# A change to a kernel

A Trainium2 kernel in raw Bass. Each change is traced through the code before it is run; then its result is given, and at the end why.

## The inputs

From the reference program:

~~~python
D_MODEL = 1024
BATCH = 1
SEQ = 512
DEPTH = 2
CTX_LEN = 256
GRID_W = 64
N_MIXERS = 4
MLP_HIDDEN = 4 * D_MODEL
N_MOD = 6
NORM_EPS = 1e-6
NEG_INF = -1e30
ATTN_HEADS = 16
ATTN_KV_HEADS = 4
ATTN_GROUP = ATTN_HEADS // ATTN_KV_HEADS
HEAD_DIM = D_MODEL // ATTN_HEADS
WINDOW = 128
ATTN_BLOCK = 128
ROPE_BASE = 10000.0
ROPE_AXIS_DIM = HEAD_DIM // 2
ROPE_FREQS = ROPE_AXIS_DIM // 2
GLA_HEADS = 4
GLA_KEY_DIM = D_MODEL // 2
GLA_VAL_DIM = D_MODEL
GLA_DK = GLA_KEY_DIM // GLA_HEADS
GLA_DV = GLA_VAL_DIM // GLA_HEADS
GLA_GATE_RANK = 16
GLA_TAU = 16.0
SCAN_CHUNK = 64
RWKV_HEAD_SIZE = 64
RWKV_HEADS = D_MODEL // RWKV_HEAD_SIZE
RWKV_DECAY_RANK = 64
RWKV_AAA_RANK = 64
RWKV_GATE_RANK = 128
RWKV_LN_EPS = 64e-5
L2_EPS = 1e-12
HGRN_EXPAND = 128
HGRN_HEADS = D_MODEL // HGRN_EXPAND
HGRN_FORGET_DIM = HGRN_HEADS * HGRN_EXPAND
HGRN_IN_DIM = D_MODEL // HGRN_HEADS
N_ATTN_LAYERS = (DEPTH + 3) // N_MIXERS
N_GLA_LAYERS = (DEPTH + 2) // N_MIXERS
DEPTH_2 = 1
CHUNK = 64
def setup_inputs(seed=0):
    out = dict(first_inputs(seed))
    for name, value in second_inputs(seed + 1).items():
        if name != "x":
            out[name + "_2"] = value
    return out
def setup_inputs(seed=0):
    import zlib
    import numpy as np
    out = dict(_drawn_inputs(seed))
    spreads = {}
    factors = {'g_post_mix': 3.098,
     'g_pre_mlp': 3.933,
     'g_post_mlp': 3.417,
     'attn_sink': 8.0,
     'gla_g_norm': 5.267,
     'mix_norm_gain_2': 5.508,
     'b_gate_2': 8.0,
     'q_gain_2': 8.0,
     'k_gain_2': 8.0,
     'rel_bias_2': 7.785,
     'ssm_lambda_re_2': 188.592,
     'ssm_lambda_im_2': 10.226,
     'ssm_log_step_2': 3.302,
     'ssm_b_re_2': 23.326,
     'ssm_b_im_2': 21.641,
     'ssm_c_re_2': 23.464,
     'ssm_c_im_2': 23.508,
     'b_glu_2': 36.629,
     'group_bias_2': 64.0,
     'expert_bias_2': 64.0,
     'ffn_norm_gain_2': 8.0}
    for name, (base, spread) in spreads.items():
        noise = np.random.default_rng([zlib.crc32(name.encode()), seed]).standard_normal(out[name].shape)
        drawn = base * np.exp(spread * noise) if base else spread * noise
        out[name] = jnp.asarray(drawn.astype(out[name].dtype))
    for name, factor in factors.items():
        out[name] = (out[name] * factor).astype(out[name].dtype)
    return out
~~~

## The kernel

This version passes the check below. Parts that the changes do not touch are left out, as marked.

~~~python
from contextlib import ExitStack
import concourse.bass as bass
import numpy as np
from concourse import mybir
F32 = mybir.dt.float32
FR = mybir.dt.float32r
I32 = mybir.dt.int32
ALU = mybir.AluOpType
ACT = mybir.ActivationFunctionType
AX = mybir.AxisListType
P = 128
D = 1024
KT = D // P
LAT, CTX = 512, 256
# ... lines 15 to 23 left out
RING, WRING, BANKS = 4, 2, 4
# ... lines 25 to 28 left out
CELLS = 7
ERING = 8
ROUTE_STEPS = (12, 16, 25, 39, 58, 60)
# ... lines 32 to 51 left out
    def dense(name, col, which=0, row=0):
# ... lines 53 to 87 left out
        dense("gla_w_o", t * P)
    for i in range(MLP_STEPS):
        for t in range(KT):
            dense("w_mlp_in", (8 * i + t) * P, 1)
        for t in range(KT):
            dense("w_mlp_out", t * P, 1, i * D)
    for t in range(4):
        dense("w_in_2", 1536 + t * P)
    for half in range(2):
        for t in (2 * half, 2 * half + 1):
            dense("w_in_2", t * P)
            dense("w_in_2", 512 + t * P)
        for t in (2 * half, 2 * half + 1):
            dense("w_in_2", 1024 + t * P)
    for t in range(16):
        dense("w_in_2", 2048 + t * P)
    for t in range(2):
        dense("w_glu_2", 2 * t * P)
    for t in range(KT):
        dense("w_branch_2", t * P)
    for t in range(KT):
        dense("w_out_2", t * P)
    for g in range(EXPERT_GROUPS):
        for e in range(EXPERTS_PER):
            for name in ("w_e_gate_2", "w_e_up_2"):
                for t in range(2):
                    dense(name, t * P, EXPERTS_PER * g + e)
        for t in range(KT):
            dense("w_e_down_2", t * P, 0, g * D)
    return tiles
class At:
    def __init__(self, kinds):
        self.kinds = kinds
        self.u = self.d = self.n = 0
        self.it = None
        self.per = (0, 0, 0)
    def enter(self, it, u, d, n):
        self.it, self.per = it, (u, d, n)
    def leave(self, trips):
        self.u += (trips - 1) * self.per[0]
        self.d += (trips - 1) * self.per[1]
        self.n += (trips - 1) * self.per[2]
        self.it, self.per = None, (0, 0, 0)
    def next_dense(self):
        self.u += 1
        self.d += 1
        self.to_dense()
    def to_dense(self):
        while self.u < len(self.kinds) and not self.kinds[self.u]:
            self.u += 1
    def _times(self, static, per, mod):
        if self.it is None or per == 0:
            return static
        assert per % mod == 0
        return self.it * (per // mod) + static
    def tile(self, add=1):
        return self._times(self.u // RING + add, self.per[0], RING)
    def landed(self):
        if self.it is None:
            return 16 * (self.u // RING + 1)
        return self.it * (16 * (self.per[0] // RING)) + 16 * (self.u // RING + 1)
    def dense(self, add):
        return self._times(self.d + add, self.per[1], 1)
    def group(self, add=1):
        return self._times(self.n + add, self.per[2], 1)
    def bank_uses(self):
        return self._times(self.n // BANKS, self.per[2], BANKS)
def parts_of(tokens):
    return [(0, LAT, 0), (LAT, T, 1)] if tokens == T else [(0, LAT, 0)]
def halves_of(tokens):
    return [(0, LAT, 0), (LAT, T, 1)] if tokens == T else [(0, 256, 0), (256, 512, 0)]
def cuts_of(tokens):
    return [(0, 384), (384, 768)] if tokens == T else [(0, 512)]
def backbone_kernel(nc, a, out_d):
    ctx = ExitStack()
    kinds = [t[0] for t in schedule()]
    NRING = len(kinds) - EXPERT_GROUPS * GROUP_TILES
    RING_USES = [len(range(i, NRING, RING)) for i in range(RING)]
    DENSE_SPLITS = sum(kinds[:NRING])
    QUADS = []
# ... lines 168 to 173 stand in the diff
            if name not in sem_cache:
                sem_cache[name] = ctx.enter_context(nc.semaphore(name))
            return sem_cache[name]
        def sb(stack, name, shape, dt=F32):
            return stack.enter_context(nc.sbuf_tensor(name, shape, dt))
        X = sb(ctx, "X", [P, KT, T])
        with ExitStack() as s0:
            PT = sb(s0, "PT", [P, PT_RING, 512])
            QB = sb(s0, "QB", [P, 2, 4, P], FR)
            SPREAD = sb(s0, "SPREAD", [P, 4, P])
            RC = sb(s0, "RC", [P, 2, 2, P])
            RCT = sb(s0, "RCT", [64, 512])
            RCS = sb(s0, "RCS", [64, 16])
            OU = sb(s0, "OU", [P, 2, 2, P])
        with ExitStack() as s7:
            PAIRS = sb(s7, "PAIRS", [P, KT, T])
        with ExitStack() as s9:
            G = sb(s9, "G", [P, 2, CELLS, KT, P], FR)
            MW0 = sb(s9, "MW0", [P, 2, 4, TILE], FR)
            HT = sb(s9, "HT", [P, 2, KT, P], FR)
        HH = sb(ctx, "HH", [P, KT, T], FR)
        HL = sb(ctx, "HL", [P, KT, T], FR)
        with ExitStack() as s8:
            A2F = sb(s8, "A2F", [P, 2, KT, T])
        A2 = sb(ctx, "A2", [P, 2, KT, T], FR)
        AH, AL = A2[:, 0, :, :], A2[:, 1, :, :]
        with ExitStack() as s11:
            MRAW = sb(s11, "MRAW", [P, ERING, TILE])
        RAW = sb(ctx, "RAW", [P, RING, TILE])
        WH = sb(ctx, "WH", [P, WRING, TILE], FR)
        WL = sb(ctx, "WL", [P, WRING, TILE], FR)
        TQ = sb(ctx, "TQ", [P, 2, T])
        TR = sb(ctx, "TR", [P, T])
        VECS = sb(ctx, "VECS", [P, NVEC])
        ROWS = sb(ctx, "ROWS", [P, NROW])
        CONST = sb(ctx, "CONST", [P, 4 * P])
        MOD = sb(ctx, "MOD", [P, 96, 2])
        MODT = sb(ctx, "MODT", [P, 20, 2])
        AMP = sb(ctx, "AMP", [P, 4, KT, 2])
        GATE = sb(ctx, "GATE", [P, 4, KT, 2])
        EPSV = sb(ctx, "EPSV", [P, 1])
        QUARTER = sb(ctx, "QUARTER", [P, 2])
        SSMP = sb(ctx, "SSMP", [P, 13, 16])
        NIL = sb(ctx, "NIL", [P, 1])
        IDENT, ONES, SWAP, HALVES = (CONST[:, i * P:(i + 1) * P] for i in range(4))
        def s6_small():
            return (3 * KT * 20 + 14 * 16 + 64 + 8 + 8 + P + 16 + 16 + 24 + 32 + 8 + 8 + 8 + 40 + 40 + 32 + 80 + 24)
        def vec(name, i=0, n=1):
            at = VEC[name][0] + i
            return VECS[:, at:at + n]
        with ExitStack() as s1:
            KDH = sb(s1, "KDH", [P, KV_HEADS, T], FR)
            KDL = sb(s1, "KDL", [P, KV_HEADS, T], FR)
            VF = sb(s1, "VF", [P, T // P, KV_HEADS, 2 * HD])
            COND = sb(s1, "COND", [P, 2, D])
            MPROD = sb(s1, "MPROD", [P, D])
            COS = sb(s1, "COS", [P, LAT])
            SIN = sb(s1, "SIN", [P, LAT])
            BAND = sb(s1, "BAND", [P, 3 * P])
            BANDF = sb(s1, "BANDF", [P, 2, P], FR)
            IDF = sb(s1, "IDF", [P, P], FR)
            TOP = sb(s1, "TOP", [P, 2, GROUP])
            SHIFT = sb(s1, "SHIFT", [P, 2, GROUP], FR)
            SINKS = sb(s1, "SINKS", [P, GROUP, GROUP])
            PICK = sb(s1, "PICK", [P, P], FR)
            DELTA = sb(s1, "DELTA", [P, 2, GROUP, GROUP])
            NEGSINK = sb(s1, "NEGSINK", [P, KV_HEADS, GROUP])
            SINKD = sb(s1, "SINKD", [P, KV_HEADS, GROUP, GROUP])
            COLS = sb(s1, "COLS", [P, 2])
        with ExitStack() as s3:
            QT = sb(s3, "QT", [P, LAT])
            KEYS = sb(s3, "KEYS", [P, 2, T])
            VT = sb(s3, "VT", [P, T // P, GLA_DV])
            B = sb(s3, "B", [P, 2, T])
            BC = sb(s3, "BC", [P, T])
            QD = sb(s3, "QD", [P, 2, LAT])
            KI = sb(s3, "KI", [P, 2, LAT])
            KEF = sb(s3, "KEF", [P, 2, T])
            KE = sb(s3, "KE", [P, T // P, P])
            O = sb(s3, "O", [P, 2, LAT])
# ... lines 254 to 277 left out
        with ExitStack() as s6:
# ... lines 279 to 294 left out
            GSLOT = sb(s6, "GSLOT", [P, CELLS, 5])
            WEIGHT = sb(s6, "WEIGHT", [P, CELLS, 4])
            LOGIT = sb(s6, "LOGIT", [P, 4, 20])
            GATES5 = sb(s6, "GATES5", [P, 4, 5])
            SEL = sb(s6, "SEL", [P, 4, CELLS * P], FR)
            MW1 = sb(s6, "MW1", [P, 2, 4, TILE], FR)
        with ExitStack() as s12:
            BEFORE = sb(s12, "BEFORE", [P, s6_small()])
            SELT = sb(s12, "SELT", [P, CELLS, LAT], FR)
# ... lines 304 to 318 left out
        def UT(t):
            return X[:, 2 * t:2 * t + 2, LAT:T]
        def quarters(x):
            return x.rearrange("p (a n) -> p a n", n=256)
        def QUERIES(h):
            return X[:, 6:8, LAT:T] if h % 2 else quarters(QT[:, :])
        def VALUES(h, m):
            return X[:, m, LAT:T] if h % 2 else VT[:, m, :]
# ... lines 327 to 378 left out
        def gla_bank(*name):
            return DP[:, GLA_AT[name] % BANKS, :]
        def gla_made(e, *name):
            e.wait_ge(mm_done, GLA_AT[name] + 1)
        def gla_free(*name):
            return bank_free[GLA_AT[name] % BANKS]
        def gla_read(e, *name):
            e.wait_ge(gla_free(*name), GLA_AT[name] // BANKS + 1)
# ... lines 387 to 400 left out
        LOGITS = X[0:40, 0:2, LAT:T]
        DP = ctx.enter_context(nc.psum_tensor("DP", [P, BANKS, 512], F32))
        XP = ctx.enter_context(nc.psum_tensor("XP", [P, 4, 512], F32))
# ... lines 404 to 410 left out
        bank_free = [sem(f"bank_read{i}") for i in range(BANKS)]
# ... lines 412 to 433 left out
        ROUTE_LOGITS, ROUTE_GROUP, ROUTE_CELLS, ROUTE_EXPERT, ROUTE_GATES, ROUTE_SLOTS = ROUTE_STEPS
        GATHER_GROUPS = 32
        expert_landed = raw_full + [sem(f"expert_landed{i}") for i in range(RING, ERING)]
        def bank(at):
            return at.n % BANKS
        def wait_group(e, at):
            e.wait_ge(mm_done, at.group())
        def wait_read(e, at, back=0):
            e.wait_ge(bank_free[(at.n - back) % BANKS], at._times((at.n - back) // BANKS + 1, at.per[2], BANKS))
        def split_high(act, at, nxt):
# ... lines 444 to 446 left out
            if at is not None and at.n:
# ... lines 448 to 474 left out
        def group_begin(pe, at):
            if at.n >= BANKS:
                pe.wait_ge(bank_free[at.n % BANKS], at.bank_uses())
        def tile_begin(pe, at):
            pe.wait_ge(raw_done[at.u % RING], at.tile())
        def feature_group(pe, at, xh, xl, cut, ready=None, ks=range(KT), wk=0):
            w = at.d % WRING
            group_begin(pe, at)
            for i, k in enumerate(ks):
                if ready is not None:
# ... lines 485 to 496 left out
        def feature_tiles_by_k(pe, at, xh, xl, cuts, ready, tiles=1, also=None):
# ... lines 498 to 506 left out
            for k in range(KT):
                ready(pe, k)
                if also is not None:
# ... lines 510 to 530 left out
        def first_tiles(pe, at, nm, tokens, plan=((0, 0), (1, 0), (0, 1), (1, 1)), also=None):
# ... lines 532 to 540 left out
            for half, (a0, b0, s) in enumerate(halves_of(tokens)):
                for k in range(KT):
                    norm_wait(pe, nm, "low", KT * half + k + 1)
                    if also is not None:
# ... lines 545 to 552 left out
        def token_tiles(pe, at, tiles, n=1, xh=HH, xl=HL, first_done=None):
# ... lines 554 to 558 left out
            for m in range(tiles):
# ... lines 560 to 566 left out
                if m == 0 and first_done is not None:
# ... lines 568 to 669 left out
        def out_square(act, nm, tokens, k, half=None):
            a0, b0 = (0, tokens) if half is None else halves_of(tokens)[half][0:2]
# ... lines 672 to 674 left out
        def out_add(dve, nm, tokens, k, half=None):
            a0, b0 = (0, tokens) if half is None else halves_of(tokens)[half][0:2]
            n = k if half is None else KT - 2 + 2 * half + k - (KT - 2)
# ... lines 678 to 695 left out
        def out_terms(dve, nm, tokens, am, half, between=None):
            a0, b0, s = halves_of(tokens)[half]
            norm_wait(dve, nm, "rstd", 2 * half + 2)
            for k in range(KT + 1):
# ... lines 700 to 702 left out
                if k >= 1:
                    norm_wait(dve, nm, "term", KT * half + k)
                    dve.tensor_tensor(X[:, k - 1, a0:b0], X[:, k - 1, a0:b0], Y[:, k - 1, a0:b0], ALU.add
                                      ).then_inc(sem("norm_x"), 1)
                if between is not None:
                    between(k)
        def in_square(act, out, nm, tokens, half, k):
# ... lines 710 to 713 left out
            act.activation(TQ[:, k % 2, a0:b0], X[:, k, a0:b0], ACT.Square).then_inc(sem("norm_squared"), 1)
# ... lines 715 to 720 left out
        def in_scale(dve, nm, tokens, am, sh, half):
# ... lines 722 to 727 left out
            for k in range(KT):
                if k >= 2:
                    norm_wait(dve, nm, "low", KT * half + k - 1)
                dve.scalar_tensor_tensor(TQ[:, k % 2, a0:b0], X[:, k, a0:b0], am(k, s), TR[:, a0:b0], ALU.mult, ALU.mult
# ... lines 732 to 752 left out
        def after(name, per=1, base=0):
            return lambda e, k: e.wait_ge(sem(name), base + per * (k + 1))
        def Xk(tokens):
            return lambda k: X[:, k, 0:tokens]
# ... lines 757 to 776 left out
        def _(sp):
# ... lines 778 to 783 left out
            for k in range(KT):
                sp.dma_start(X[:, k, :], a["x"][:, k, :]).then_inc(sem(f"x_landed{k // 4}"), 16)
# ... lines 786 to 794 left out
            sp.wait_ge(sem("route"), ROUTE_CELLS)
            group_of = [sp.value_load(GROUP_OF[0:1, c:c + 1], min_val=0, max_val=EXPERT_GROUPS - 1) for c in range(CELLS)]
            for i in range(RING):
                sp.wait_ge(raw_done[i], RING_USES[i])
            for i, (c, kind) in enumerate(QUADS):
# ... lines 800 to 807 left out
            for k in range(KT):
                sp.wait_ge(sem("quad_read"), len(QUADS) + k + 1)
                sp.dma_start(out_d[:, k, :], X[:, k, 0:LAT]).then_inc(sem("stored"), 16)
            sp.wait_ge(sem("stored"), 16 * KT)
        @block.gpsimd
        def _(pool):
# ... lines 814 to 840 left out
            for c in range(CELLS):
                pool.tensor_scalar(SELT[:, c, :], DROW, SLOT[:, c:c + 1], None, ALU.is_equal).then_inc(sem("slots_picked"), 1)
        @block.tensor
        def _(pe):
# ... lines 845 to 928 left out
            for b in range(BANKS):
# ... lines 930 to 1023 left out
            def first_outputs(k):
                pe.wait_ge(sem("gla_low"), k + 1)
                for t in range(2):
                    last = three(pe, DP[:, (GLA_FIRST + len(GLA_AT) + t) % BANKS, :], WH[:, t, k * P:(k + 1) * P], WL[:, t, k * P:(k + 1) * P],
# ... lines 1028 to 1197 left out
            for b in range(BANKS):
# ... lines 1199 to 1260 left out
            def router_product(k):
# ... lines 1262 to 1265 left out
                if k == 0:
                    pe.matmul(XP[0:20, 0, :], RWHL[:, k, 0, :], AL[:, k, 0:LAT], start=False, stop=False)
                if k == KT - 1:
                    last.then_inc(sem("router_made"), 1)
            def token_turns(k):
                for h in range(2):
                    group_begin(pe, at)
                    for m in range(4):
                        last = pe.transpose(DP[:, bank(at), m * P:(m + 1) * P], (AH, AL)[h][:, k, m * P:(m + 1) * P].bitcast(F32), IDENT)
                    last.then_inc(mm_done, 1)
                    at.n += 1
            for t in range(KT):
                if t == 0:
                    feature_tiles_by_k(pe, at, HH, HL, c512, after("merged_low"))
                else:
                    feature_tile(pe, at, HH, HL, c512)
                if t >= 1:
                    if t == 1:
                        pe.wait_ge(sem("router_split"), 2)
                    router_product(t - 1)
            assert at.n == DENSE_GROUPS
            token_turns(0)
            router_product(KT - 1)
            norm_wait(pe, "ffn", "added", KT - 1)
            for m in range(4):
                last = pe.matmul(XP[:, 2, m:m + 1], TR[:, m * P:(m + 1) * P], ONES[:, 0:1], start=True, stop=True)
            last.then_inc(sem("norm_summed"), 1)
            pe.wait_ge(sem("router_split"), 3)
            for m in range(4):
                last = pe.transpose(XP[:, 0, m * 40:(m + 1) * 40], LOGITS[:, m // 2, m % 2 * P:m % 2 * P + P], IDENT[0:40, 0:40])
            last.then_inc(sem("router_made"), 1)
            token_turns(1)
            token_turns(2)
            pe.wait_ge(sem("route"), ROUTE_GROUP)
            pe.matmul(XP[:, 1, 0:16], TRI[:, :], RT[:, 3, 0:16], start=True, stop=True)
            pe.matmul(XP[:, 1, 16:32], ONES, RT[:, 3, 0:16], start=True, stop=True).then_inc(sem("router_made"), 1)
            for k in range(3, KT):
                token_turns(k)
            def slot_weights():
                pe.wait_ge(sem("tokens_selected"), 12)
                pe.matmul(XP[:, 2, :].rearrange("p (m n) -> p m n", n=P), ONES, DIAG, start=True, stop=True).then_inc(sem("router_made"), 1)
                pe.wait_ge(sem("route"), ROUTE_GATES)
                for c in range(CELLS):
                    for m in range(4):
                        last = pe.matmul(XP[:, 3, 10 * c:10 * c + 10], SEL[:, m, c * P:(c + 1) * P],
                                         GATE10[:, m, :, :].rearrange("p h e -> p (h e)"), start=(m == 0), stop=(m == 3))
                last.then_inc(sem("router_made"), 1)
            for b in range(BANKS):
                wait_read(pe, at, b + 1)
            pe.wait_ge(sem("tokens_selected"), 8)
            for o, k in enumerate(GATHER_ORDER):
                if o == 5:
                    slot_weights()
                for h in range(2):
                    for a0, b0 in ((0, LAT), (LAT, CELLS * P)):
                        group_begin(pe, at)
                        for m in range(4):
                            last = pe.matmul(DP[:, bank(at), 0:b0 - a0], HTOK(k, h)[:, m * P:(m + 1) * P], SEL[:, m, a0:b0],
                                             start=(m == 0), stop=(m == 3))
                        last.then_inc(mm_done, 1)
                        at.n += 1
            for b in range(BANKS):
                wait_read(pe, at, b + 1)
            def quad(i, c, kind):
                pe.wait_ge(sem("expert_taken"), 4 * i + 4)
                if i >= BANKS:
                    pe.wait_ge(sem("quad_read"), i - BANKS + 1)
                if kind >= 4:
                    pe.wait_ge(sem("turned_low"), 2 * c + 2)
                out = DP[:, i % BANKS, :].rearrange("p (a n) -> p a n", n=P)
                for k in range(KT):
                    xh, xl = (G[:, h, c, k, :] if kind < 4 else HT[:, h, k, :] for h in range(2))
                    wh, wl = (MW(i, h)[:, :, k * P:(k + 1) * P] for h in range(2))
                    last = three(pe, out, xh, xl, wh, wl, k == 0, k == KT - 1)
                last.then_inc(sem("quad_made"), 1)
            def turn(c):
                pe.wait_ge(sem("hidden_made"), 4 * c + 4)
                if c:
                    pe.wait_ge(sem("turned_low"), 2 * c)
                for f in range(KT):
# ... lines 1346 to 1355 stand in the diff
            pe.wait_ge(sem("quad_read"), len(QUADS))
# ... lines 1357 to 1365 stand in the diff
        def _(act):
            at, nxt = At(kinds), At(kinds)
            nxt.to_dense()
            act.wait_ge(loads, 16 * NLOADS)
            act.wait_ge(sem("cond_landed"), 16)
            for s in range(2):
                act.activation(SIG[:, s, :], COND[:, s, :], ACT.Sigmoid).then_inc(cond_done, 1)
            act.wait_ge(cond_done, 5)
            for s in range(2):
                act.activation(COND_TURNED[:, :, s], DPF[:, s * D:(s + 1) * D:P], ACT.Copy).then_inc(cond_done, 1)
            def mod_copied(j, t):
                act.wait_ge(sem("mod_turned"), j + 1)
                act.sem_inc(raw_done[t % RING], 1)
                if j >= 2:
                    act.wait_ge(sem("mod_product"), j - 1)
                for half in range(2):
                    act.activation(WT(j)[:, 512 * half:512 * half + 512], DP[:, 2 * (j % 2) + half, :], ACT.Copy).then_inc(sem("mod_copied"), 1)
            def mod_kept(j, t):
                act.wait_ge(sem("mod_product"), j + 1)
                act.activation(MODT[:, t, :], XP[:, 2 + j % 2, 0:2], ACT.Copy).then_inc(sem("mods_kept"), 1)
            for k in range(KT):
                if k < len(TURNED_MODS):
                    mod_copied(k, TURNED_MODS[k])
                act.wait_ge(sem(f"x_landed{k // 4}"), 64)
                norm_square(act, "pre0", Xk(T), T, k)
                if 0 < k <= len(TURNED_MODS):
                    mod_kept(k - 1, TURNED_MODS[k - 1])
            split_high(act, None, nxt)
            split_high(act, None, nxt)
            act.wait_ge(sem("eps_set"), 2)
            norm_rstd(act, "pre0", T)
            act.dma_start(COS[:, :], a["rope"][:, 0:LAT]).then_inc(rope_loads, 16)
            act.dma_start(SIN[:, :], a["rope"][:, LAT:2 * LAT]).then_inc(rope_loads, 16)
            act.dma_start(BAND[:, :], a["rope"][:, 2 * LAT:]).then_inc(rope_loads, 16)
            norm_high(act, "pre0", T, shift(0, 0))
            at.u = 16
            def copy_group(out, scale=1.0):
                wait_group(act, at)
                act.activation(out, DP[:, bank(at), 0:384] if out.shape[-1] == 384 else DP[:, bank(at), 0:out.shape[-1]],
                               ACT.Copy, scale=scale).then_inc(bank_free[bank(at)], 1)
                at.n += 1
            def copy_feature(r, scale):
                if r >= 2:
                    act.wait_ge(sem("rope_low"), rope_splits(r - 2))
                for c in range(2):
                    copy_group(TQ[:, r % 2, 384 * c:384 * c + 384], scale)
                at.u += 1
                at.d += 1
            def rope_high(r):
                act.wait_ge(sem("rope_done"), r + 1)
                if r >= 2:
                    for e in range(2):
                        act.activation(A2[64 * e:64 * e + 64, e, r - 2, :], TQ[64 * e:64 * e + 64, r % 2, :], ACT.Copy
                                       ).then_inc(sem("rope_high"), 1)
                else:
                    for e in range(2):
                        for half in range(2):
                            act.activation(KDH[64 * half:64 * half + 64, 2 * r + e, :], TQ[64 * e:64 * e + 64, r % 2, :],
                                           ACT.Copy).then_inc(sem("rope_high"), 1)
            act.wait_ge(rope_loads, 48)
            act.activation(IDF[:, :], IDENT, ACT.Copy).then_inc(sem("band_ready"), 1)
            act.activation(BANDF[:, :, :], BAND[:, :].rearrange("p (b n) -> p b n", n=P)[:, 0:3:2, :], ACT.Copy
                           ).then_inc(sem("band_ready"), 1)
            act.wait_ge(sem("sink_steps"), 2)
            for g in range(KV_HEADS):
                act.activation(KDL[64:P, g, :], ONES[64:P, 0:1].to_broadcast((64, T)), ACT.Copy, scale=COLS[64:P, 0:1]
                               ).then_inc(sem("band_ready"), 1)
            split_high_behind(act, at, nxt, 2)
            copy_feature(0, 1.0)
            split_high_behind(act, at, nxt, 2)
            copy_feature(1, 1.0)
            for r in range(2, 10):
                rope_high(r - 2)
                if r > 2:
                    split_high(act, at, nxt)
                copy_feature(r, QUERY)
            split_high(act, at, nxt)
            rope_high(8)
            for m in range(T // P):
                wait_group(act, at)
# ... lines 1446 to 1891 left out
            for t in range(KT):
# ... lines 1893 to 1897 left out
                act.activation(AH[:, t, 0:LAT], X[:, t, 0:LAT], ACT.Copy, scale=vec("ffn_gain", t)).then_inc(sem("norm_high"), 1)
                norm_square(act, "ffn", Xk(LAT), LAT, t)
                at.n, at.u, at.d = at.n + 1, at.u + 1, at.d + 1
            act.wait_ge(sem("router_made"), 1)
# ... lines 1902 to 1910 left out
                    act.wait_ge(sem("route"), ROUTE_LOGITS)
# ... lines 1912 to 1918 left out
            for o, k in enumerate(GATHER_ORDER):
                if o == 2:
                    act.wait_ge(sem("route"), ROUTE_EXPERT)
                    act.activation(RT[:, 6, 0:16], RT[:, 6, 0:16], ACT.Exp).then_inc(sem("route_exp"), 1)
                    act.preload_act_table(ACT.Silu)
                for h in range(2):
                    for a0, b0 in ((0, 4), (4, CELLS)):
                        wait_group(act, at)
                        act.activation(G[:, h, a0:b0, k, :], DP[:, bank(at), 0:P * (b0 - a0)].rearrange("p (c n) -> p c n", n=P),
# ... lines 1928 to 1930 left out
                if o == 5:
                    act.wait_ge(sem("router_made"), 4)
                    act.activation(DROW, XP[:, 2, :], ACT.Copy).then_inc(sem("route_exp"), 1)
            def quad_left(i, c, kind):
                act.wait_ge(sem("quad_made"), i + 1)
                if kind < 4:
# ... lines 1937 to 1939 left out
                    if n == 0:
                        act.wait_ge(sem("route"), ROUTE_SLOTS)
                    act.activation(SILU(n), DP[:, i % BANKS, 0:256], ACT.Silu, scale=GSLOT[:, c, 4:5]).then_inc(sem("expert_silu"), 1)
                else:
                    at_k = 4 * (kind - 4)
                    act.activation(G[:, 0, c, at_k:at_k + 4, :].rearrange("p k n -> p (k n)"), DP[:, i % BANKS, :], ACT.Copy
# ... lines 1946 to 1951 left out
            for i, (c, kind) in enumerate(QUADS):
                if i:
                    quad_left(i - 1, *QUADS[i - 1])
                if kind == 1 and c:
                    turned_high(c - 1)
                if kind == 4 and c == CELLS - 1:
                    turned_high(c)
                if 2 <= i + 1 < len(QUADS):
# ... lines 1960 to 1963 left out
        def _(dve):
# ... lines 1965 to 1967 left out
            def sink_constants():
# ... lines 1969 to 1972 left out
                dve.tensor_reduce(COLS[:, 0:1], IDENT[:, 64:68], AX.X, ALU.max).then_inc(sem("sink_steps"), 1)
# ... lines 1974 to 2059 left out
            def maxima(n, g, b, near):
                w, q = P * (len(near) + 2), n % 2
                for c in range(GROUP):
                    i = 4 * n + c
                    dve.wait_ge(sem("scored"), i + 1)
                    dve.tensor_reduce(TOP[:, q, c:c + 1], DPF[:, i % 2 * 1024 + 768 - w:i % 2 * 1024 + 768], AX.X, ALU.max
# ... lines 2066 to 2129 left out
            def boundary(out, nm, tokens, g, am, sh, y_add=None, between=None):
                for half, k in PAIR[0:2]:
                    if y_add is not None:
# ... lines 2133 to 2135 left out
                if y_add is not None:
                    y_add(KT - 2, 1)
                out_add(dve, out, tokens, KT - 2, 1)
                def last_half(k):
                    if k == 0 and y_add is not None:
# ... lines 2141 to 2147 left out
                if between is not None:
# ... lines 2149 to 2482 left out
            def maxima2(u):
# ... lines 2484 to 2495 left out
                dve.tensor_reduce(st[:, 0:2].unsqueeze(2), SS[:, u % 2, :, 0:w], AX.X, ALU.min).then_inc(sem("shift_ready2"), 1)
# ... lines 2497 to 2638 left out
            def add_to_x(t):
                dve.tensor_tensor(X[:, t, 0:LAT], DP[:, bank(at), :], X[:, t, 0:LAT], ALU.add
# ... lines 2641 to 2643 left out
                ins.then_inc(sem("route"), 1)
                steps[0] += 1
                dve.wait_ge(sem("route"), steps[0])
            for t in range(KT):
# ... lines 2648 to 2654 left out
                dve.scalar_tensor_tensor(AL[:, t, 0:LAT], X[:, t, 0:LAT], vec("ffn_gain", t), AH[:, t, 0:LAT].bitcast(F32),
# ... lines 2656 to 2676 left out
            def first_of(src, top, out):
                route(dve.tensor_tensor(r4(out), r4(src), over4(top), ALU.is_ge))
                route(dve.tensor_tensor(r4(out), r4(out), pref, ALU.mult))
                route(dve.tensor_reduce(r1(13), r4(out), AX.X, ALU.max))
                route(dve.tensor_tensor(r4(out), r4(out), over4(13), ALU.is_ge))
            dve.wait_ge(sem("router_made"), 2)
# ... lines 2683 to 2691 left out
            route(dve.tensor_reduce(r1(2), r4(0), AX.X, ALU.max))
# ... lines 2693 to 2697 left out
            dve.wait_ge(sem("router_made"), 3)
            route(dve.tensor_copy(COUNT[:, :, :].rearrange("p m g -> p (m g)"), XP[:, 1, 16:32]))
            route(dve.tensor_reduce(GROUPS.unsqueeze(2), COUNT[:, :, :].rearrange("p m g -> p g m"), AX.X, ALU.add))
            route(dve.tensor_tensor(ABOVE[:, 0:4, :], GROUPS.unsqueeze(2).to_broadcast((P, 4, 4)),
                                    IOTA[:, 0:LAT:P].unsqueeze(1).to_broadcast((P, 4, 4)), ALU.is_gt))
            route(dve.tensor_reduce(WHOLE.unsqueeze(2), ABOVE[:, 0:4, :], AX.X, ALU.add))
            route(dve.tensor_tensor_scan(UPTO, ONES[:, 0:4], WHOLE, 0.0, ALU.mult, ALU.add))
            route(dve.tensor_tensor(START, UPTO, WHOLE, ALU.subtract))
            route(dve.tensor_tensor(ABOVE[:, :, 0:3], IOTA[:, 0:8].unsqueeze(2).to_broadcast((P, 8, 3)),
                                    START[:, 1:4].unsqueeze(1).to_broadcast((P, 8, 3)), ALU.is_ge))
            route(dve.tensor_reduce(GROUPF[:, :].unsqueeze(2), ABOVE[:, :, 0:3], AX.X, ALU.add))
            route(dve.tensor_copy(GROUP_OF[:, :], GROUPF[:, :]))
            assert steps[0] == ROUTE_CELLS
            route(dve.tensor_scalar(OFF[:, 0, :], START, float(P), None, ALU.mult))
            for m in range(1, 4):
                route(dve.tensor_tensor(OFF[:, m, :], OFF[:, m - 1, :], COUNT[:, m - 1, :], ALU.add))
            route(dve.tensor_tensor(COUNT[:, :, :].rearrange("p m g -> p (m g)"), XP[:, 1, 0:16],
                                    OFF[:, :, :].rearrange("p m g -> p (m g)"), ALU.add))
            route(dve.tensor_tensor(COUNT[:, :, :], COUNT[:, :, :], r4(3), ALU.mult))
            route(dve.tensor_reduce(DEST.unsqueeze(2), COUNT[:, :, :], AX.X, ALU.add))
            route(dve.tensor_scalar(ROWAT, DEST, -float(LAT), None, ALU.add))
            for m in range(4):
                dve.tensor_scalar(SEL[:, m, 0:LAT], IOTA[:, :], DEST[:, m:m + 1], None, ALU.is_equal).then_inc(sem("tokens_selected"), 1)
                dve.tensor_scalar(SEL[:, m, LAT:CELLS * P], IOTA[:, 0:CELLS * P - LAT], ROWAT[:, m:m + 1], None, ALU.is_equal
                                  ).then_inc(sem("tokens_selected"), 1)
            for m in range(4):
                dve.tensor_scalar(DIAG[:, m, :], IDENT, DEST[:, m:m + 1], None, ALU.mult).then_inc(sem("tokens_selected"), 1)
            elg = EL[:, :, :].rearrange("p m (g e) -> p (m g) e", g=4)
            ohg = RT[:, 3, 0:16].unsqueeze(2).to_broadcast((P, 16, 4))
            route(dve.tensor_tensor(elg, elg, ohg, ALU.mult))
            el = EL[:, :, :].rearrange("p m (g e) -> p m g e", g=4)
            route(dve.tensor_tensor(r4(4), el[:, :, 0, :], el[:, :, 1, :], ALU.add))
            route(dve.tensor_tensor(r4(5), el[:, :, 2, :], el[:, :, 3, :], ALU.add))
            route(dve.tensor_tensor(r4(4), r4(4), r4(5), ALU.add))
            route(dve.tensor_reduce(r1(7), r4(4), AX.X, ALU.max))
            route(dve.tensor_tensor(r4(6), r4(4), over4(7), ALU.subtract))
            assert steps[0] == ROUTE_EXPERT
            first_of(4, 7, 8)
            route(dve.scalar_tensor_tensor(RT[:, 9, 0:16], RT[:, 8, 0:16], NEG, RT[:, 4, 0:16], ALU.mult, ALU.add))
            route(dve.tensor_reduce(r1(10), r4(9), AX.X, ALU.max))
            first_of(9, 10, 11)
            route(dve.tensor_tensor(r4(8), r4(8), r4(11), ALU.add))
            dve.wait_ge(sem("route_exp"), 2)
            route(dve.tensor_reduce(r1(2), r4(1), AX.X, ALU.add))
            route(dve.tensor_tensor(r4(6), r4(6), r4(8), ALU.mult))
            route(dve.tensor_reduce(r1(7), r4(6), AX.X, ALU.add))
            route(dve.tensor_tensor(r1(7), r1(7), r1(2), ALU.mult))
            route(dve.reciprocal(r1(10), r1(7)))
            route(dve.tensor_tensor(GATES5[:, :, 0:4], r4(6), over4(10), ALU.mult))
            route(dve.tensor_copy(GATE10[:, :, 0, :], GATES5[:, :, :]))
            route(dve.tensor_tensor(GATE10[:, :, 1, :], GATES5[:, :, :], GATE10[:, :, 0, :].bitcast(F32), ALU.subtract))
            assert steps[0] == ROUTE_GATES
            def expert_low(i, t):
                j = 4 * i + t
                dve.wait_ge(hi_done, DENSE_SPLITS + j + 1)
                dve.tensor_tensor(MW(i, 1)[:, t, :], MRAW[:, j % ERING, :], MW(i, 0)[:, t, :].bitcast(F32), ALU.subtract
                                  ).then_inc(sem("expert_taken"), 1)
            def quad_left(i, c, kind):
                if kind < 4:
                    n = 4 * c + kind
                    dve.wait_ge(sem("expert_silu"), n + 1)
                    if c and kind == 0:
                        dve.wait_ge(sem("hidden_turned"), 2 * c)
                    dve.scalar_tensor_tensor(HID[:, 256 * kind:256 * kind + 256], DP[:, i % BANKS, 256:512], WEIGHT[:, c, kind:kind + 1],
                                             SILU(n), ALU.mult, ALU.mult).then_inc(sem("hidden_made"), 1)
                    dve.sem_inc(sem("quad_read"), 1)
                else:
                    at_k = 4 * (kind - 4)
                    dve.wait_ge(sem("out_high"), 2 * c + kind - 3)
                    high, low = (G[:, h, c, at_k:at_k + 4, :].rearrange("p k n -> p (k n)") for h in range(2))
                    dve.tensor_tensor(low, DP[:, i % BANKS, :], high.bitcast(F32), ALU.subtract).then_inc(sem("quad_read"), 1)
            def turned_low(c):
                for half in range(2):
                    dve.wait_ge(sem("turned_high"), 2 * c + half + 1)
                    high, low = (HT[:, h, 4 * half:4 * half + 4, :].rearrange("p f n -> p (f n)") for h in range(2))
                    dve.tensor_tensor(low, XP[:, half, :], high.bitcast(F32), ALU.subtract).then_inc(sem("turned_low"), 1)
            for t in range(4):
                expert_low(0, t)
            dve.wait_ge(sem("router_made"), 5)
            route(dve.tensor_reduce(GSLOT[:, :, :], XP[:, 3, 0:10 * CELLS].rearrange("p (c h e) -> p c e h", h=2, e=5), AX.X, ALU.add))
            route(dve.tensor_tensor(WEIGHT[:, :, :], GSLOT[:, :, 0:4], GSLOT[:, :, 4:5].to_broadcast((P, CELLS, 4)), ALU.mult))
# ... lines 2779 to 2784 stand in the diff
                if kind == 1 and c:
                    turned_low(c - 1)
                if kind == 4 and c == CELLS - 1:
                    turned_low(c)
# ... lines 2789 to 2795 stand in the diff
def feature_major(v):
    return np.ascontiguousarray(v.reshape(-1, P).T)
def kernel(**inputs):
    import concourse.bacc as _bacc
    from concourse.bass_utils import run_bass_kernel_spmd as _run
    x = {k: np.ascontiguousarray(v) for k, v in inputs.items()}
    w = {
        "w_mod": x["w_mod"], "attn_w_qkv": x["attn_w_qkv"], "attn_w_o": x["attn_w_o"], "w_mlp_in": x["w_mlp_in"],
        "w_mlp_out": x["w_mlp_out"], "gla_w_in": x["gla_w_in"], "gla_w_o": x["gla_w_o"], "w_in_2": x["w_in_2"],
        "w_branch_2": x["w_branch_2"], "w_out_2": x["w_out_2"], "w_e_gate_2": x["w_e_gate_2"][0],
        "w_e_up_2": x["w_e_up_2"][0], "w_e_down_2": x["w_e_down_2"].reshape(1, -1, D),
    }
    tiles = schedule()
    stream = np.zeros((len(tiles), P, TILE), np.float32)
    for i, (_, name, which, row, col) in enumerate(tiles):
        if name == "w_glu_2":
            two = x[name][0][:, col:col + 2 * P].reshape(4, P, 2, P)
            stream[i] = two.transpose(1, 2, 0, 3).reshape(P, TILE)
        elif name == "w_mod":
            stream[i] = w[name][which, :, col:col + P].T
        else:
            stream[i] = w[name][which, row:row + D, col:col + P].reshape(KT, P, P).transpose(1, 0, 2).reshape(P, TILE)
    gla_bias = x["gla_gate_bias"][0].reshape(2, 4, P).transpose(2, 1, 0).reshape(P, 8)
    vec = np.concatenate([
        feature_major(x["b_mod"]), feature_major(x["g_pre_mix"]),
        feature_major(x["g_post_mix"]), feature_major(x["g_pre_mlp"]), feature_major(x["g_post_mlp"]), gla_bias,
        feature_major(x["gla_g_norm"]), feature_major(x["mix_norm_gain_2"]), feature_major(x["b_gate_2"]),
        np.tile(x["q_gain_2"][0], 2)[:, None], np.tile(x["k_gain_2"][0], 2)[:, None], feature_major(x["ssm_d_2"]),
        feature_major(x["b_glu_2"]), feature_major(x["ffn_norm_gain_2"]), feature_major(x["ssm_lambda_re_2"]),
        feature_major(x["ssm_lambda_im_2"]), feature_major(np.repeat(x["ssm_log_step_2"][0], HD)),
    ], axis=1)
    row = np.concatenate([x["attn_sink"][0], x["group_bias_2"][0], x["expert_bias_2"][0]])
    row = np.ascontiguousarray(np.broadcast_to(row[None], (P, NROW)))
    cond = np.ascontiguousarray(np.broadcast_to(np.stack([x["c"][0], x["c_ctx"]])[None], (P, 2, D)))
    i = np.arange(P)
    const = np.concatenate([np.eye(P), np.ones((P, P)), i[:, None] == (i ^ 16)[None], (i[:, None] // HD) == (i[None] // HD)],
                           axis=1).astype(np.float32)
    pos = np.arange(LAT)
    inv = np.float32(10000.0) ** (-np.arange(16, dtype=np.float32) * np.float32(2.0) / np.float32(32))
    r = i % HD
    where = np.where((r // 32 == 0)[:, None], (pos // HD)[None], (pos % HD)[None]).astype(np.float32)
    angle = where * inv[r % 16][:, None]
    sign = np.where(r % 32 < 16, -1.0, 1.0)[:, None]
    j = np.arange(3 * P)
    band = np.where(np.abs(j[None] - P - i[:, None]) <= P, 0.0, NEG)
    rope = np.concatenate([np.cos(angle), sign * np.sin(angle), band], axis=1).astype(np.float32)
    same = (i[:, None] // CHUNK) == (i[None] // CHUNK)
    causal = np.stack([same & (i[:, None] <= i[None]), same & (i[:, None] >= i[None])], axis=1).astype(np.float32)
    gla_down = np.zeros((P, KT, 64), np.float32)
    gla_up = np.zeros((64, 512), np.float32)
    for d in range(2):
        gla_down[:, :, 32 * d:32 * d + 16] = x["gla_w_gate_down"][0, d].reshape(KT, P, 16).transpose(1, 0, 2)
        gla_up[32 * d:32 * d + 16] = x["gla_w_gate_up"][0, d]
    c = np.arange(LAT)
    distance = np.clip(i[:, None] - c[None] + 384, -63, 256) + 63
    rel = x["rel_bias_2"][0][:, distance].reshape(4, 2, P, LAT).transpose(0, 2, 1, 3)
    ssm = np.zeros((16, P, 4, P), np.float32)
    for t in range(16):
        for g in range(2):
            group, at = 2 * t + g, 32 * (t % 4) + 16 * g
            states = slice(HD * g, HD * g + HD)
            for z, (b, cc) in enumerate([("ssm_b_re_2", "ssm_c_re_2"), ("ssm_b_im_2", "ssm_c_im_2")]):
                ssm[t, at:at + 16, z, states] = x[b][0, group].T
                ssm[t, states, 2 + z, at:at + 16] = x[cc][0, group].T
    router = np.concatenate([x["w_group_router_2"][0], x["w_expert_router_2"][0]], axis=1)
    select = np.zeros((P, 4, P), np.float32)
    for e in range(4):
        select[e, e] = 1.0
    both = np.concatenate([x["x"][0], x["ctx"][0]], axis=0)
    arrays = {
        "stream": stream, "cond": cond, "vec": np.ascontiguousarray(vec), "row": row, "const": const, "rope": rope,
        "causal": causal, "gla_down": gla_down.reshape(P, 512), "gla_up": gla_up,
        "rel": np.ascontiguousarray(rel), "ssm": ssm, "select": select,
        "iota": np.ascontiguousarray(np.broadcast_to(np.arange(LAT, dtype=np.float32)[None], (P, LAT))),
        "router": np.ascontiguousarray(router.reshape(KT, P, 20).transpose(1, 0, 2).reshape(P, KT * 20)),
        "x": np.ascontiguousarray(both.T.reshape(KT, P, T).transpose(1, 0, 2)),
    }
    nc = _bacc.Bacc("TRN2", target_bir_lowering=False, num_devices=1, dynamic_dma_scratch_size=1024)
    args = {name: nc.dram_tensor("in_" + name, v.shape, mybir.dt.from_np(v.dtype), kind="ExternalInput").ap()
            for name, v in arrays.items()}
# ... lines 2876 to 2879 left out
~~~

## The check

Each version is built for the chip and then run in the instruction-level simulator with its race detector on. The run must end, and the outputs must be finite and agree with the reference within bounds. A version can fail by a data race, a semaphore race, a deadlock, NaN or inf, wrong values, a read of memory that it has not written, or a refusal by the build. The simulator fills memory that was never written with NaN and refuses most reads of bytes that still belong to an earlier tile. The race detector takes semaphore waits and drains, with what follows from them, as order. Queue order serves between TensorE's matmuls and transposes, except in the row-tile case below; on another engine it does not order a compute instruction's write after an earlier compute instruction's read, whatever the distance. It also counts as data races, when nothing orders them, two engines on one PSUM bank and 32-partition quadrant, reads included; two matmuls from different row tiles of one tiling mode into one bank and quadrant; and two Pool instructions in which different Q7 cores both read or both write the same 16 partitions, the cores being counted from each operand's start partition. A wait on an engine's compute instruction covers its earlier compute instructions. Most reads of SBUF or PSUM bytes last written under another tensor's name are refused, padding included.

## Change 1, to the kernel above

~~~diff
--- before.py
+++ after.py
@@ -168,6 +168,10 @@
     for c in range(CELLS):
         QUADS += [(c, 0), (c, 1)] + [(c - 1, 4), (c - 1, 5)] * (c > 0) + [(c, 2), (c, 3)]
     QUADS += [(CELLS - 1, 4), (CELLS - 1, 5)]
+    EARLY = 4
+    EARLY_AT = [QUADS.index((EARLY - 1, 5)) + BANKS + 3 * k // 2 for k in range(KT)]
+    def early_product(i):
+        return EARLY_AT.index(i) if i in EARLY_AT else None
     with ctx:
         sem_cache = {}
         def sem(name):
@@ -1346,10 +1350,23 @@
                     last = pe.transpose(XP[:, f // 4, f % 4 * P:f % 4 * P + P], HID[:, f * P:(f + 1) * P], IDENT)
                     if f % 4 == 3:
                         last.then_inc(sem("hidden_turned"), 1)
+            def early_cells(k):
+                if k == 0:
+                    pe.wait_ge(sem("slots_picked"), EARLY)
+                    pe.wait_ge(sem("route"), ROUTE_SLOTS)
+                if k >= 2:
+                    pe.wait_ge(sem("tokens_selected"), 12 + k - 1)
+                for c in range(EARLY):
+                    for h in range(2):
+                        last = pe.matmul(XP[:, 2 + k % 2, :], G[:, h, c, k, :], SELT[:, c, :], start=(c == 0 and h == 0),
+                                         stop=(c == EARLY - 1 and h == 1))
+                last.then_inc(sem("router_made"), 1)
             for i, (c, kind) in enumerate(QUADS):
                 if kind == 4 and c == CELLS - 1:
                     turn(c)
                 quad(i, c, kind)
+                if early_product(i) is not None:
+                    early_cells(early_product(i))
                 if kind == 0 and c:
                     turn(c - 1)
             pe.wait_ge(sem("slots_picked"), CELLS)
@@ -1357,9 +1374,9 @@
             for k in range(KT):
                 if k >= BANKS:
                     pe.wait_ge(sem("quad_read"), len(QUADS) + k - BANKS + 1)
-                for c in range(CELLS):
+                for c in range(EARLY, CELLS):
                     for h in range(2):
-                        last = pe.matmul(DP[:, k % BANKS, :], G[:, h, c, k, :], SELT[:, c, :], start=(c == 0 and h == 0),
+                        last = pe.matmul(DP[:, k % BANKS, :], G[:, h, c, k, :], SELT[:, c, :], start=(c == EARLY and h == 0),
                                          stop=(c == CELLS - 1 and h == 1))
                 last.then_inc(sem("quad_made"), 1)
         @block.scalar
@@ -2779,6 +2796,9 @@
             assert steps[0] == ROUTE_SLOTS
             for t in range(4):
                 expert_low(1, t)
+            def early_added(k):
+                dve.wait_ge(sem("router_made"), 5 + k + 1)
+                dve.tensor_tensor(X[:, k, 0:LAT], XP[:, 2 + k % 2, :], X[:, k, 0:LAT], ALU.add).then_inc(sem("tokens_selected"), 1)
             for i, (c, kind) in enumerate(QUADS):
                 if i:
                     quad_left(i - 1, *QUADS[i - 1])
@@ -2789,7 +2809,10 @@
                 if 2 <= i + 1 < len(QUADS):
                     for t in range(4):
                         expert_low(i + 1, t)
+                if i and early_product(i - 1) is not None:
+                    early_added(early_product(i - 1))
             quad_left(i, c, kind)
+            dve.wait_ge(sem("tokens_selected"), 12 + KT)
             for k in range(KT):
                 dve.wait_ge(sem("quad_made"), len(QUADS) + k + 1)
                 dve.tensor_tensor(X[:, k, 0:LAT], DP[:, k % BANKS, :], X[:, k, 0:LAT], ALU.add).then_inc(sem("quad_read"), 1)
~~~

### Trace

1. Hunks in order.
 - Hunk 1 adds `EARLY = 4`, the index list `EARLY_AT` and `early_product`.
 - Hunk 2 adds `early_cells(k)` on the tensor queue. It reads `G` cells 0 to 3 and `SELT[:, 0:4]`, writes `XP` banks 2 and 3, waits on `slots_picked`, `route` and `tokens_selected`, and increments `router_made`. It is called after `quad(i)`.
 - Hunk 3 makes the final `DP` products run over cells 4 to 6, with the start flag at `c == EARLY`.
 - Hunk 4 adds `early_added(k)` on the vector queue. It reads `XP` bank 2 + k%2, updates `X[:, k, 0:LAT]` and increments `tokens_selected`.
 - Hunk 5 calls it in the vector loop and adds a wait for `12 + KT`.

2. Index arithmetic. `QUADS` has indices 0 to 3 for cell 0. Cell c ≥ 1 then takes six from 4 + 6(c-1): (c,0), (c,1), (c-1,4), (c-1,5), (c,2), (c,3). Cell 4 starts at 22, so (3,5) is at 25. Cell 6 takes 34 to 39, and (6,4), (6,5) are 40 and 41, giving 42 entries. `EARLY_AT` is 29 + 3k//2: 29, 30, 32, 33, 35, 36, 38, 39. All eight are distinct and below 42, so each product is issued once on the tensor queue. The vector loop serves product i at trip i+1, that is at 30, 31, 33, 34, 36, 37, 39 and 40; all of these trips exist.

3. Are the four cells final when `early_cells(0)` reads them? Kinds 4 and 5 overwrite `G[:, h, c, 0:4]` and `G[:, h, c, 4:8]` with the expert output, and cell 3 finishes at quad 25. `quad(29)` executes `pe.wait_ge(sem("quad_read"), i - BANKS + 1)`, which is 26. The 26th increment belongs to quad 25's `dve.tensor_tensor(low, ...)`. That subtraction waited for `out_high` at 2·3 + 5 - 3 = 8, so ACT's high writes up to that quad precede it. Quads 0 to 25 include both output quads of cells 0 to 3. The expert quads that read those cells as inputs are earlier too, so the bytes are final.

4. The `quad_read` count mixes attached increments with `dve.sem_inc`. Could quad 26's bare increment supply the 26th early? The Trainium skill's PSUM page warns that an increment on a sequencer instruction is no completion signal. In the printed code, quad 26's `sem_inc` comes after an engine instruction that waits for `expert_silu`. The same counter already releases a `DP` bank for overwriting: `quad(29)` reuses bank 1, which quad 25 used, under the same threshold of 26. The new read uses that very threshold and nothing tighter. `sem_inc`'s lowering is not printed. What remains is that the existing reuse of quad 25's bank at 26 already needs quad 25's subtraction to be finished, and that subtraction is the instruction that writes the low half of `G`. No separate order is demanded.

5. `SELT`. The Pool loop increments `slots_picked` once per c, and the previous final wait was `CELLS` = 7, matching seven increments. `slots_picked >= 4` therefore means cells 0 to 3 are written. `SELT` overlays the `s6` area after `BEFORE`. Its 7·512 = 3584 floats per partition equal `SEL`'s 4·896 = 3584, so it stands where `SEL` was if `s6_small` sums as named. `SEL`'s last readers, the gather matmuls, are earlier on the tensor queue. The waits that let Pool start are in left-out lines 814 to 840. Could Pool hang on something later than quad 29? The `SELT` loop is the last printed part of its program and needs `DROW` and `SLOT`, which come from routing; no printed line makes it depend on late quads. Those lines are unseen, so this stays as residual uncertainty.

6. `XP` bank 2 was last written by the `DIAG` product (`router_made` 4) and read by ACT into `DROW`. `SELT` is computed from `DROW`, so four picked slots follow that read through the Pool's dependence on it. Bank 3 held the slot weights, read by the vector reduction into `GSLOT`. The steps run to `ROUTE_SLOTS` = 60, and `pe.wait_ge(sem("route"), ROUTE_SLOTS)` at k = 0 follows that read. k = 1, the first to touch bank 3, is later on the same queue. `turn` uses `XP[:, f // 4, ...]`, banks 0 and 1 only. `turn` and the early products share no bank here.

7. Bank reuse. `router_made` reaches 5 in `slot_weights`: the router product gives 1, the transposes 2, the counts 3, then 4 and 5. Early products give 6 to 13, and `early_added(k)` waits for k + 6: 6 for k = 0, 9 for k = 3, 13 for k = 7. `tokens_selected` was 8 + 4 = 12, and add k raises it to 13 + k. For k = 2 the tensor queue waits for 13, which is add 0 done; for k = 7 it waits for 18, which is add 5 done. So bank 2 + k%2 is free before its `start=True`. The final wait of 20 matches 12 + 8. Both counters have one printed incrementing engine each, so no foreign increment can satisfy a threshold.

8. Deadlock test. Product 2 at tensor trip 32 needs add 0, done in vector trip 30. That trip needs quad 29, the splits for quad 31 and product 0, all of which depend on tensor work before trip 32. Product 3 at 33 needs add 1 in trip 31. Product 4 at 35 needs add 2 in trip 33, which needs product 2 at 32 and quad 32. Product 7 at 39 needs add 5 in trip 37, whose product was issued at 36. `turned_low(4)` in vector trip 29 needs `turn(4)`, issued after quad 28. For the expert splits, `MW` has two visible generations, so splits for i+1 need only quad i-1. `expert_low(i + 1)` precedes the add within a trip, so the tensor engine's weights are not held behind it. No cycle appears.

9. Flags and operands. Each early group has 4·2 = 8 matmuls, start on c = 0, h = 0 and stop on c = 3, h = 1. The output is 512 fp32, exactly one bank. The last groups have 3·2 = 6, starting at c = 4. Stationary and moving are the same FR operands as before. The Trainium skill's PSUM page says a start clears the written bits of one bank only, so interleaved `DP` and `XP` groups do not disturb each other. The add has one PSUM input and one SBUF input, which is within that page's limit.

10. `X[:, k, 0:LAT]`. ACT's last printed reads of it are the `AH` copy and the "ffn" square, both before routing. The early add is reached through `router_made` 6, which postdates them, and it follows `add_to_x` by a long chain of waits. The final add reads what the early add wrote, under `dve.wait_ge(sem("tokens_selected"), 12 + KT)`. Stores wait on `quad_read` beyond 42, which the early adds do not increment, and `quad_made` is likewise untouched, so all final thresholds keep their meaning.

11. Values. X + (cells 0 to 3) + (cells 4 to 6) is the former sum in another fp32 order. Each cell contributes once, in one of the two ranges.

12. No fault was found. The riskiest new access is the early read of `G[:, h, 3, k, :]`, closed by the `quad_read` 26 wait inside `quad(29)`. The Pool's unseen waits are the remaining doubt. The forecast is a pass.

Verdict before the run: it passes the check (chance of passing: 87 in 100).

### Result

The version passed the check.

## Why change 1 passed

A near version failed with a semaphore race:

~~~text
SemaphoreRace: DVE (I-24170) increments semaphore 128:quad_read from 26 to 27 and is not ordered after PE (I-14541)'s wait for it >= 26, which can be met by DVE (I-24159) (incremented it to 26) and also by this update: on hardware the wait may pass after either.
~~~

From that version to this one:

~~~diff
--- before.py
+++ after.py
@@ -170,8 +170,7 @@
     QUADS += [(CELLS - 1, 4), (CELLS - 1, 5)]
     EARLY = 4
-    EARLY_BEGIN = QUADS.index((EARLY - 1, 5)) + 1
+    EARLY_AT = [QUADS.index((EARLY - 1, 5)) + BANKS + 3 * k // 2 for k in range(KT)]
     def early_product(i):
-        k = (i - EARLY_BEGIN) // 2
-        return k if i >= EARLY_BEGIN and (i - EARLY_BEGIN) % 2 == 0 and k < KT else None
+        return EARLY_AT.index(i) if i in EARLY_AT else None
     with ctx:
         sem_cache = {}
@@ -1356,5 +1355,4 @@
                     pe.wait_ge(sem("slots_picked"), EARLY)
                     pe.wait_ge(sem("route"), ROUTE_SLOTS)
-                    pe.wait_ge(sem("quad_read"), EARLY_BEGIN)
                 if k >= 2:
                     pe.wait_ge(sem("tokens_selected"), 12 + k - 1)
~~~

The weakest place is the read of `G[:, h, 3, k, :]` after quad 25 writes its low half. Product 0 now follows `quad(29)`, which first waits for `expert_taken` ≥ 4·29 + 4 = 120. `expert_low(29, 3)` gives that count in vector trip 28, after `quad_left` for quads 25, 26 and 27. So `quad_read` has passed 26 before `pe.wait_ge(sem("quad_read"), i - BANKS + 1)` tests for 26.

The near version ran product 0 after `quad(26)`, with its own `pe.wait_ge(sem("quad_read"), EARLY_BEGIN)`, also 26. There `expert_taken` 108 covers only the `quad_left` calls up to quad 24, a count of 25. Quad 26 was already issued, so its vector side could raise 26 to 27 before the wait passed.

Counting vector instructions from I-24159, quad 25's subtraction, gives eight for `expert_low(27, t)`, one wait, one product, then `dve.sem_inc(sem("quad_read"), 1)` as I-24170. Likely its bareness matters: the passing version's wait for `router_made` 6 can also see 7, but both come from matmuls.

The deciding rule is the message's: this wait could also be met by a later increment that nothing ordered after it or after the increments that it counted. The `router_made` wait that passed shows that not every later increment is refused. The order that closes the `quad_read` wait comes from the code.

On a chip. No chip run of this version is shown, and a pass in the simulator leaves that open.

The trace in hindsight. Step 4 came closest: it asked whether quad 26's bare increment could stand in, which is the near version's fault, but closed it through the existing bank reuse without finding what protects that reuse.

Step 12 is false where it says "closed by the `quad_read` 26 wait inside `quad(29)`". A wait for 26 alone raced in the near version; the `expert_taken` wait for 120, just before it in `quad`, puts the count at 28 or more first. Step 3 also omits it.

Step 7's remark about foreign increments does not cover the same engine's later ones, the kind the message names.

Steps 4 and 5 admitted unprinted matter: the lowering of `sem_inc` and Pool's waits. The pass settles these for the simulator only.

To carry over. When a change adds or moves a wait on a counter that a bare `sem_inc` also raises, check whether an earlier wait on the same queue already covers the wanted increment, or whether work already issued can raise the count once more by an increment not ordered after those that the wait counts.
